# A change to a kernel

A Trainium2 kernel in raw Bass. Each change is traced through the code before it is run; then its result is given, and at the end why.

## The inputs

From the reference program:

~~~python
D_MODEL = 1024
BATCH = 1
SEQ = 256
DEPTH = 1
CHUNK = 64
Q_BLOCK = 128
DSA_HEADS = 8
DSA_HEAD_DIM = D_MODEL // DSA_HEADS
IDX_HEADS = 8
IDX_DIM = 64
IDX_TOPK_MAX = 256
GLA_HEADS = 4
GLA_DK = D_MODEL // 2 // GLA_HEADS
GLA_DV = D_MODEL // GLA_HEADS
GATE_RANK = 16
GATE_TAU = 16.0
N_EXPERTS = 32
TOP_K = 4
D_FF = D_MODEL
SWIGLU_LIMIT = 7.0
SWIGLU_ALPHA = 1.702
EXPERT_BLOCK = 128
EPS = 1e-6
IN_SIZES = (DSA_HEADS * DSA_HEAD_DIM, DSA_HEADS * DSA_HEAD_DIM, DSA_HEADS * DSA_HEAD_DIM,
            IDX_HEADS * IDX_DIM, IDX_DIM, IDX_HEADS,
            GLA_HEADS * GLA_DK, GLA_HEADS * GLA_DK, GLA_HEADS * GLA_DV, GLA_HEADS * GLA_DV,
            GATE_RANK, D_MODEL, D_MODEL)
IN_WIDTH = sum(IN_SIZES)
kernel_name = 'hybrid_dsa_gla_moe_adaln_block'
_drawn_inputs = setup_inputs
def setup_inputs(seed: int = 0) -> dict:
    key = jax.random.key(seed)
    ks = jax.random.split(key, 24)
    D = D_MODEL
    def nrm(k, shape, scale):
        return jax.random.normal(k, shape, jnp.float32) * scale
    return {
        'x': nrm(ks[0], (BATCH, SEQ, D), 1.0),
        'c': nrm(ks[1], (BATCH, D), 1.0),
        'w_ada': nrm(ks[2], (DEPTH, D, 6 * D), D ** -0.5),
        'b_ada': nrm(ks[3], (DEPTH, 6 * D), 0.02),
        'norm1_g': 1.0 + nrm(ks[4], (DEPTH, D), 0.02),
        'w_in': nrm(ks[5], (DEPTH, D, IN_WIDTH), D ** -0.5),
        'w_gate_lr': nrm(ks[6], (DEPTH, GATE_RANK, GLA_HEADS * GLA_DK), GATE_RANK ** -0.5),
        'b_gate': nrm(ks[7], (DEPTH, GLA_HEADS * GLA_DK), 0.1),
        'gla_norm_g': 1.0 + nrm(ks[8], (DEPTH, GLA_DV), 0.02),
        'w_branch_a': nrm(ks[9], (DEPTH, DSA_HEADS * DSA_HEAD_DIM, D), (DSA_HEADS * DSA_HEAD_DIM) ** -0.5),
        'w_branch_b': nrm(ks[10], (DEPTH, GLA_HEADS * GLA_DV, D), (GLA_HEADS * GLA_DV) ** -0.5),
        'w_out': nrm(ks[11], (DEPTH, D, D), D ** -0.5),
        'norm2_g': 1.0 + nrm(ks[12], (DEPTH, D), 0.02),
        'router_w': nrm(ks[13], (DEPTH, D, N_EXPERTS), D ** -0.5),
        'router_b': nrm(ks[14], (DEPTH, N_EXPERTS), 0.01),
        'w_gate_up': nrm(ks[15], (DEPTH, N_EXPERTS, D, 2 * D_FF), D ** -0.5),
        'b_gate_up': nrm(ks[16], (DEPTH, N_EXPERTS, 2 * D_FF), 0.02),
        'w_down': nrm(ks[17], (DEPTH, N_EXPERTS, D_FF, D), D_FF ** -0.5),
        'b_down': nrm(ks[18], (DEPTH, N_EXPERTS, D), 0.02),
        'final_g': 1.0 + nrm(ks[19], (D,), 0.02),
    }
def setup_inputs(seed=0):
    import zlib
    import numpy as np
    out = dict(_drawn_inputs(seed))
    spreads = {}
    factors = {'gla_norm_g': 3.889,
     'b_gate_up': 6.732,
     'b_down': 8.0,
     'final_g': 7.897,
     'router_b': 3.764}
    for name, (base, spread) in spreads.items():
        noise = np.random.default_rng([zlib.crc32(name.encode()), seed]).standard_normal(out[name].shape)
        drawn = base * np.exp(spread * noise) if base else spread * noise
        out[name] = __import__('jax').numpy.asarray(drawn.astype(out[name].dtype))
    for name, factor in factors.items():
        out[name] = (out[name] * factor).astype(out[name].dtype)
    return out
~~~

## The kernel

This version passes the check below. Parts that the changes do not touch are left out, as marked.

~~~python
import itertools
import math
from contextlib import ExitStack
import concourse.bass as bass
from concourse import mybir
F32 = mybir.dt.float32
I32 = mybir.dt.int32
BF16 = mybir.dt.bfloat16
ALU = mybir.AluOpType
ACT = mybir.ActivationFunctionType
AX = mybir.AxisListType
ds = bass.ds
P = 128
# ... lines 14 to 16 left out
GATE_TAU = 16.0
TOP_K = 4
# ... lines 19 to 24 left out
SLOTS = 64
PLAN = (
# ... lines 27 to 39 left out
    + [("gm2", "A"), ("gm3", "A"), ("ab2", "V"), ("wa0", "V"), ("wa1", "V"), ("ab3", "V")]
    + [("wa2", "V"), ("wa3", "V"), ("ab4", "V"), ("wb0", "V"), ("wb1", "V"), ("ab5", "V")]
    + [("wb2", "V"), ("wb3", "V"), ("ab6", "V"), ("wo0", "V"), ("wo2", "V"), ("ab7", "V"), ("wo1", "V"), ("wo3", "V")]
    + [("hh0", "A"), ("hh1", "A"), ("rp0", "A"), ("rl0", "V"), ("hh2", "A"), ("hh3", "A"), ("rp1", "A"), ("rl1", "V"), ("rt", "V"), ("te", "V"), ("wt", "A")]
)
# ... lines 45 to 51 stand in the diff
    + [("qi", 0, "qi1"), ("qa", 0, "qa1"), ("qa", 1, "qa3"), ("qb", 0, "qb1"), ("kb", 0, "kb1"), ("ka", 0, "ka1"),
       ("ka", 1, "ka3"), ("vb", 0, "vb1"), ("vb", 1, "vb3"), ("va", 0, "va1"), ("va", 1, "va3"), ("gb", 0, "gb1"),
       ("gb", 1, "gb3")]
    + [p for r, (kind, c) in enumerate((k, c) for k in ("ga", "gm", "wa", "wb") for c in range(2))
       for p in ((kind, c, f"{kind}{2 * c + 1}"), ("ada", 4 + r, f"sum{r}"))]
    + [("wo", 0, "wo1"), ("wo", 1, "wo3")]
)
PIECE_NO = {(kind, c): n for n, (kind, c, _) in enumerate(PIECES)}
def hybrid_block(nc, x, c, w_ada, b_ada, norm1_g, w_in, w_gate_lr, b_gate, gla_norm_g, w_branch_a, w_branch_b, w_out,
                 norm2_g, router_w, router_b, w_gate_up, b_gate_up, w_down, b_down, final_g, out):
    _, T, D = x.shape
    TT, KT = T // P, D // P
    H = D // P
    IH = 8
    GH = 4
    DV = D // GH
    NCH = T // CHUNK
    RANK = w_gate_lr.shape[1]
    E = w_gate_up.shape[1]
    MAXB = E + T * TOP_K // SLOTS
    NP2 = 4
    assert TT == 2 and KT == 8 and D // GH // 2 == P and w_gate_lr.shape[2] == GH * P and E == 32
    sizes = dict(qa=D, ka=D, va=D, qi=IH * IDX_DIM, ki=IDX_DIM, wi=IH, qb=GH * P, kb=GH * P, vb=D, gb=D, lr=RANK, ga=D, gm=D)
# ... lines 75 to 83 left out
    with ExitStack() as ctx:
        KB = 1024
        base = 16512
        def sb(name, at_kb, shape, dt=F32):
            return nc.alloc_sbuf_tensor_at(name, shape, dt, offset=base + int(at_kb * KB))
        def sem(name):
            return ctx.enter_context(nc.semaphore(name))
        piece = [sb(f"piece{i}", 16 * i, [P, KT, 512]) for i in range(NP2)]
        gu_slot = [sb(f"gu_slot{j}", 8 * j, [P, 2048]) for j in range(8)]
        dn_slot = [sb(f"dn_slot{j}", 64 + 8 * j, [P, 2, D]) for j in range(4)]
        bd = sb("bd", 96, [E, D])
        bias3 = sb("bias3", 100, [3 * E, 2 * D], BF16)
        vb = sb("vb", 64, [P, TT, D])
# ... lines 97 to 101 left out
        S = [None, sb("S1", 72, [P, GH * DV]), sb("S2", 84, [P, GH * DV]), sb("S3", 92, [P, GH * DV])]
# ... lines 103 to 109 left out
        xs = sb("xs", 104, [P, TT, D])
# ... lines 111 to 143 left out
        fgb = sb("fgb", 190, [P, D])
        ident = sb("ident", 194, [P, P])
        ones = sb("ones", 194.5, [P, P])
        inv32 = sb("inv32", 195, [P, P])
        stack = sb("stack", 197.0, [P, 32])
        before = sb("before", 195.5, [P, P])
# ... lines 150 to 179 left out
        rs = small("rs", [P, 8])
        rt_a = small("rt_a", [P, 8])
        rt_b = small("rt_b", [P, 8])
# ... lines 183 to 186 left out
        chosen = sb("chosen", 185.5, [P, TT, E])
        eexp = sb("eexp", 185.75, [P, TT, E])
        wts = sb("wts", 186, [P, TT, E])
        slot_id = sb("slot_id", 186.25, [P, TT, E])
        blocks = sb("blocks", 186.5, [P, E])
        blk_t = sb("blk_t", 186.75, [P, E])
        cum = sb("cum", 187, [P, E])
# ... lines 194 to 200 stand in the diff
        rpart = sb("rpart", 152, [P, T])
        eof = small("eof", [1, MAXB + 1])
        need_w = small("need_w", [1, MAXB + 1])
        table_e = small("table_e", [1, MAXB + 1], I32)
        table_w = small("table_w", [1, MAXB + 1], I32)
# ... lines 206 to 208 left out
        expert_no = small("expert_no", [3 * E, 1])
        of_block = small("of_block", [3 * E, MAXB + 1])
        primer = small("primer", [P, 14])
        usedf = small("usedf", [1, E])
        iota = small("iota", [P, SLOTS])
# ... lines 214 to 219 stand in the diff
        sig = sb("sig", 134, [P, 512])
        ucl = sb("ucl", 136, [P, 512])
        act_t = sb("act_t", 138, [P, 512])
        actT = sb("actT", 140, [P, 4, P])
        ysb = sb("ysb", 142, [P, 512])
        sel = sb("sel", 144, [P, TT, SLOTS])
        selw = sb("selw", 144.5, [P, TT, 2, SLOTS])
        selwT = sb("selwT", 145.5, [P, T])
        wT = sb("wT", 147, [E, T])
        esel = sb("esel", 148, [3 * E, SLOTS], BF16)
        final = sb("final", 0, [P, TT, D])
        junk2 = sb("junk2", 132, [P, D])
        bank = [ctx.enter_context(nc.psum_tensor(f"bank{i}", [P, 512], F32)) for i in range(8)]
        sum_bank = [[bank[6], bank[7]], [bank[0], bank[1]]]
        gu_bank = [bank[4], bank[5]]
        x_bank, a_bank = bank[2], bank[3]
        tile_full = sem("tile_full")
        out_act = sem("out_act")
        out_dve = sem("out_dve")
        piece_in = [sem(f"piece_in{i}") for i in range(NP2)]
        x_in, wsm_in, wgl_in, late_in = (sem(n) for n in ("x_in", "wsm_in", "wgl_in", "late_in"))
        param_in, param_full, param_out = (sem(n) for n in ("param_in", "param_full", "param_out"))
        g2_in, fg_in, brow_in = sem("g2_in"), sem("fg_in"), sem("brow_in")
        modq_ready = sem("modq_ready")
        pool_step, dve_step, act_step = sem("pool_step"), sem("dve_step"), sem("act_step")
        consts_ready = sem("consts_ready")
        gain1_ready = sem("gain1_ready")
        csig_ready, silc_ready, xss_ready, xvar_ready, xroot_ready, xn_ready = (
            sem(n) for n in ("csig_ready", "silc_ready", "xss_ready", "xvar_ready", "xroot_ready", "xn_ready"))
        softp_ready, gsum_ready, gexp_ready, gdiff_ready, gdec_ready, kd_ready = (
            sem(n) for n in ("softp_ready", "gsum_ready", "gexp_ready", "gdiff_ready", "gdec_ready", "kd_ready"))
        rel_used, at_masked, s_ready = sem("rel_used"), sem("at_masked"), sem("s_ready")
        nmx_ready, exp_ready, prob_ready, gsig_ready = sem("nmx_ready"), sem("exp_ready"), sem("prob_ready"), sem("gsig_ready")
        oss_ready, ovar_ready, oroot_ready, yb_ready = (sem(n) for n in ("oss_ready", "ovar_ready", "oroot_ready", "yb_ready"))
        merged_ready, x2_ready, x2ss_ready, x2var_ready, x2root_ready, h2_ready = (
            sem(n) for n in ("merged_ready", "x2_ready", "x2ss_ready", "x2var_ready", "x2root_ready", "h2_ready"))
        eofc_ready = sem("eofc_ready")
        rneg_ready, rexp_ready, chosen_ready, wts_ready, tables_ready = (
            sem(n) for n in ("rneg_ready", "rexp_ready", "chosen_ready", "wts_ready", "tables_ready"))
        gu_in = [sem(f"gu_in{j}") for j in range(8)]
        dn_in = [sem(f"dn_in{j}") for j in range(4)]
        bgu_in, bd_in = sem("bgu_in"), sem("bd_in")
# ... lines 262 to 268 stand in the diff
        gu_full, gcl_ready, ucl_ready, sig_ready, gs_ready, act_ready = (
# ... lines 270 to 276 stand in the diff
        def tile(name):
            return bank[NUMBER[name] % 8]
        def wait_tile(eng, name):
            eng.wait_ge(tile_full, NUMBER[name] + 1)
        def wait_read(eng, name):
# ... lines 282 to 285 left out
        def wait_out(eng, name):
            eng.wait_ge(out_act if TAKER[name] == "A" else out_dve, OUT_COUNT[name])
        class Steps:
            def __init__(self, eng, own):
                self.eng, self.own, self.count, self.last = eng, own, {}, None
            def __call__(self, ins, signal=None):
# ... lines 292 to 294 left out
                self.last = (signal, self.count[signal.name])
            def settle(self):
                self.eng.wait_ge(*self.last)
        block = ctx.enter_context(nc.Block())
        @block.sync
        def _(sp):
            def load_expert_piece(e, j):
                if j < 8:
                    sp.dma_start(gu_slot[j][:], w_gate_up[0, e, j * P:(j + 1) * P, :] if isinstance(e, int) else
                                 w_gate_up[0, ds(e, 1), j * P:(j + 1) * P, :].rearrange("a p n -> p (a n)")).then_inc(gu_in[j], 16)
                else:
                    i = j - 8
                    rows = slice(2 * i * P, 2 * (i + 1) * P)
                    sp.dma_start(dn_slot[i][:].rearrange("p r n -> p (r n)"),
                                 w_down[0, e, rows, :].rearrange("(p r) n -> p (r n)", r=2) if isinstance(e, int) else
                                 w_down[0, ds(e, 1), rows, :].rearrange("a (p r) n -> p (a r n)", r=2)).then_inc(dn_in[i], 16)
            for n, (kind, i, last) in enumerate(PIECES):
                if n >= NP2:
                    wait_read(sp, PIECES[n - NP2][2])
                sp.dma_start(piece[n % NP2][:], piece_source(kind, i)).then_inc(piece_in[n % NP2], 16)
                if n == 3:
                    sp.dma_start(wsm[:, :, 0:96], columns(w_in, col["ki"], 96)).then_inc(wsm_in, 16)
                    sp.dma_start(wsm[:, :, 96:P], columns(w_in, col["lr"], 32)).then_inc(wsm_in, 16)
                if n == 4:
                    sp.dma_start(wgl[:], w_gate_lr[0]).then_inc(wgl_in, 16)
                if n == 7:
                    sp.dma_start(gng[:], gla_norm_g[0:1, :].to_broadcast([P, DV])).then_inc(late_in, 16)
                    sp.dma_start(wr[:], router_w[0].rearrange("(k p) n -> p k n", p=P)).then_inc(late_in, 16)
                    sp.dma_start(rb[:], router_b[0:1, :]).then_inc(late_in, 16)
                if kind in ("wa", "wb"):
                    wait_tile(sp, "o3")
                    load_expert_piece(0, 8 + 2 * (kind == "wb") + i)
            for j in range(8):
                user = [last for n, (_, _, last) in enumerate(PIECES) if n % NP2 == j // 2][-1]
                wait_read(sp, user)
                load_expert_piece(0, j)
            sp.wait_ge(tables_ready, 1)
            with sp.Fori(1, E) as e:
                free = sp.value_load(table_used[0:1, ds(e, 1)], min_val=1, max_val=MAXB + 1)
                for j in range(12):
                    here, used = (gu_in[j], gu_used[j]) if j < 8 else (dn_in[j - 8], (dn_used + [y_full])[j - 8])
                    sp.wait_ge(here, 16 * e)
# ... lines 337 to 345 stand in the diff
        def _(pool):
            step = Steps(pool, pool_step)
            step(nc.gpsimd.memset(ident[:], 0.0))
            step(nc.gpsimd.memset(ones[:], 1.0))
            step(nc.gpsimd.memset(inv32[:], 1.0 / 32))
            step(nc.gpsimd.memset(stack[:], 0.0))
            step(nc.gpsimd.iota(iota[:], [[1, SLOTS]], base=0, channel_multiplier=0, allow_small_or_imprecise_dtypes=True))
            step.settle()
            step(nc.gpsimd.affine_select(out=ident[:], in_=ident[:], compare_op=ALU.not_equal, fill=1.0, base=0,
                                         pattern=[[-1, P]], channel_multiplier=1))
            for q in range(4):
                v = stack[32 * q:32 * q + 32, :]
                step.settle()
                step(nc.gpsimd.affine_select(out=v, in_=v, compare_op=ALU.not_equal, fill=1.0, base=0,
                                             pattern=[[-1, 32]], channel_multiplier=1))
            step.settle()
            step(nc.gpsimd.affine_select(out=before[:], in_=ones[:], compare_op=ALU.is_gt, fill=0.0, base=0,
                                         pattern=[[1, P]], channel_multiplier=-1))
            step(nc.gpsimd.memset(reset[:], 1.0))
            step.settle()
# ... lines 366 to 372 left out
            pool.dma_start(sc2g[:], norm2_g[0:1, :].to_broadcast([P, D])).then_inc(g2_in, 16)
            for part, dst in ((2, gt1), (3, sh2), (5, gt2), (4, fgb)):
                pool.dma_start(dst[:], b_ada[0:1, part * D:(part + 1) * D].to_broadcast([P, D])).then_inc(brow_in, 16)
# ... lines 376 to 378 left out
            pool.dma_start(bd[:], b_down[0]).then_inc(bd_in, 16)
            wait_out(pool, "ab5")
            pool.dma_start(fgb[:], final_g.rearrange("(a n) -> a n", a=1).to_broadcast([P, D])).then_inc(fg_in, 16)
            step(nc.gpsimd.iota(steps8[:], [[SLOTS, T // SLOTS]], base=0, channel_multiplier=0,
                                allow_small_or_imprecise_dtypes=True))
            step.settle()
            step(nc.gpsimd.memset(steps8[:, 0:1], -1.0))
            for i in range(3):
                step(nc.gpsimd.iota(expert_no[E * i:E * (i + 1), :], [[0, 1]], base=0, channel_multiplier=1,
                                    allow_small_or_imprecise_dtypes=True))
                step.settle()
            step(nc.gpsimd.iota(number[:], [[0, 1]], base=0, channel_multiplier=1,
                                allow_small_or_imprecise_dtypes=True), numbers_ready)
            wait_out(pool, "ab7")
            pool.wait_ge(h2_ready, 4)
            for q in range(2):
                step.settle()
                step(nc.gpsimd.tensor_copy(gt2q[64 * q:64 * q + 64, :], gt2[64 * q:64 * q + 64, 512 * q:512 * q + 512]), gate_ready)
# ... lines 397 to 408 stand in the diff
            A = nc.scalar.activation
            act.dma_start(param_rows[0:KT, :], c[0].rearrange("(k p) -> k p", p=P)).then_inc(param_in, 16)
            act.dma_start(param_rows[KT:3 * KT, :], b_ada[0, 0:2 * D].rearrange("(k p) -> k p", p=P)).then_inc(param_in, 16)
            act.dma_start(param_rows[3 * KT:4 * KT, :], norm1_g[0].rearrange("(k p) -> k p", p=P)).then_inc(param_in, 16)
            act.dma_start(param_rows[4 * KT:4 * KT + GH, :], b_gate[0].rearrange("(h p) -> h p", p=P)).then_inc(param_in, 16)
            act.dma_start(xs[:], x[0].rearrange("(t p) n -> p t n", p=P)).then_inc(x_in, 16)
            def take(name, *ops):
                wait_tile(act, name)
                for n, (o, i, f, kw) in enumerate(ops):
# ... lines 418 to 423 left out
            step(A(params[:], bank[7][:, 0:4 * KT + GH], ACT.Copy), param_out)
            step.settle()
            step(A(csig[:], ccol, ACT.Sigmoid), csig_ready)
            act.wait_ge(x_in, 16)
            for t in range(TT):
                step(A(xn[:, t, :], xs[:, t, :], ACT.Square, accum_out=sq[:, t:t + 1]), xss_ready)
            act.wait_ge(xvar_ready, 1)
            step(A(root[:, 0:TT], sqe[:, 0:TT], ACT.Sqrt), xroot_ready)
            for i in range(4):
                take(f"ada{i}", (modp[i][:], tile(f"ada{i}")[:], ACT.Copy, {}))
            act.wait_ge(gain1_ready, 1)
            take("xT1", *[(hT[:, k, 0:P], tile("xT1")[:, (k % 4) * P:(k % 4 + 1) * P], ACT.Identity,
                           dict(scale=gain1[:, k:k + 1], bias=shift1[:, k:k + 1])) for k in range(4, 8)])
            take("small", (kiT[0:64, :], tile("small")[0:64, 0:T], ACT.Copy, {}),
                 (kiT[64:P, :], tile("small")[0:64, 0:T], ACT.Copy, {}),
                 (wiT[:], tile("small")[64:64 + IH, 0:T], ACT.Copy, dict(scale=float(IH) ** -0.5)),
                 (lrT[:], tile("small")[96:96 + RANK, 0:T], ACT.Copy, {}))
            for i in range(2):
                take(f"qi{i}", (qiT[:, 2 * i:2 * i + 2, :].rearrange("p a b -> p (a b)"), tile(f"qi{i}")[:], ACT.Copy,
                                dict(scale=IDX_DIM ** -0.5)))
            take("wi", (wis[:].rearrange("p t h -> p (t h)"), tile("wi")[:, 0:TT * IH], ACT.Copy, {}))
# ... lines 445 to 447 left out
            step.settle()
            step(A(softp[:], z[:], ACT.Abs))
            step.settle()
            step(A(softp[:], softp[:], ACT.Exp, scale=-1.0))
            step.settle()
            step(A(softp[:], softp[:], ACT.Ln, bias=1.0), softp_ready)
            def take_qk(dst, kind, i):
                take(f"{kind}{i}", (dst[:, 2 * i:2 * i + 2, :].rearrange("p a b -> p (a b)"), tile(f"{kind}{i}")[:], ACT.Copy, {}))
# ... lines 456 to 471 left out
            step(A(decay[:].rearrange("p h n -> p (h n)"), gsum[:].rearrange("p h n -> p (h n)"), ACT.Exp,
                   scale=1.0 / GATE_TAU), gdec_ready)
# ... lines 474 to 519 left out
            for i in range(4):
                wait_tile(act, f"o{i}")
                for j in range(2):
                    step(A(ojunk[:], tile(f"o{i}")[:, j * DV:(j + 1) * DV], ACT.Square,
                           accum_out=sq[:, 2 * i + j:2 * i + j + 1]), oss_ready)
# ... lines 525 to 554 left out
            def take_partial(t):
                take(f"rp{t}", (rpart[:, t * P:(t + 1) * P], tile(f"rp{t}")[:, 0:P], ACT.Copy, {}))
# ... lines 557 to 568 left out
            step(A(warm[:, 1:2], ident[:, 0:1], ACT.Exp))
            for t in range(TT):
                act.wait_ge(rneg_ready, t + 1)
                step(A(eexp[:, t, :], lg[:, t, 0:E], ACT.Exp, bias=nr8[:, t:t + 1]), rexp_ready)
            act.wait_ge(gath_full, 1)
            step(A(gx[:], x_bank[:], ACT.Copy), gx_out)
            act.wait_ge(gxT_full, 1)
            step(A(xg[:].rearrange("p j s -> p (j s)"), x_bank[:], ACT.Copy), xg_out)
            take("wt", (wT[:], tile("wt")[0:E, 0:T], ACT.Copy, {}))
            act.wait_ge(tables_ready, 1)
            nb = act.value_load(table_n[0:1, 0:1], min_val=1, max_val=MAXB)
            with act.Fori(0, nb) as g:
                g1_ = act.snap(g + 1)
                g2_ = act.snap(g + 2)
                act.wait_ge(gu_full, g1_)
                A(sig[:], gu_bank[0][:], ACT.Sigmoid, scale=ALPHA).then_inc(sig_ready, 1)
                act.wait_ge(gath_full, g2_)
                A(gx[:], x_bank[:], ACT.Copy).then_inc(gx_out, 1)
                act.wait_ge(actT_full, g1_)
                A(actT[:].rearrange("p c s -> p (c s)"), a_bank[:], ACT.Copy).then_inc(actT_out, 1)
                act.wait_ge(gxT_full, g2_)
                A(xg[:].rearrange("p j s -> p (j s)"), x_bank[:], ACT.Copy).then_inc(xg_out, 1)
                act.wait_ge(selwT_full, g1_)
                act.wait_ge(sc_full, g1_)
                A(selwT[:], gu_bank[1][:, 0:T], ACT.Copy).then_inc(selw_out, 1)
            step(A(warm[:, 0:1], ident[:, 0:1], ACT.Sqrt))
            for t in range(TT):
                for q in range(2):
                    act.wait_ge(add_done, 2 * t + q + 1)
                    step.settle()
                    step(A(junk2[:, 0:512], xs[:, t, 512 * q:512 * q + 512], ACT.Square, accum_out=sq[:, 2 * q + t:2 * q + t + 1]),
                         fss_ready)
# ... lines 601 to 609 stand in the diff
            step = Steps(dve, dve_step)
            def chain(ins, signal=None):
                step(ins, signal)
                step.settle()
            def inverse_root(n, count, seen, var_ready, root_ready, first=0, done=None):
                c_ = slice(first, first + n)
                dve.wait_ge(*seen)
                chain(V.tensor_scalar(sqe[:, c_], sq[:, c_], 1.0 / count, EPS, ALU.mult, ALU.add), var_ready)
                dve.wait_ge(root_ready, 1 if n > 1 else first + 1)
                chain(V.reciprocal(rt_a[:, c_], root[:, c_]))
                chain(V.tensor_tensor(rt_b[:, c_], rt_a[:, c_], rt_a[:, c_], ALU.mult))
                chain(V.tensor_tensor(rt_b[:, c_], rt_b[:, c_], sqe[:, c_], ALU.mult))
                chain(V.tensor_scalar(rt_b[:, c_], rt_b[:, c_], -0.5, 1.5, ALU.mult, ALU.add))
                chain(V.tensor_tensor(rs[:, c_], rt_a[:, c_], rt_b[:, c_], ALU.mult), done)
# ... lines 624 to 626 left out
            inverse_root(TT, D, (xss_ready, TT), xvar_ready, xroot_ready)
            for t in range(TT):
                step(V.tensor_scalar(xn[:, t, :], xs[:, t, :], rs[:, t:t + 1], None, ALU.mult), xn_ready)
            chain(V.tensor_scalar(bcol[:, KT:2 * KT], bcol[:, KT:2 * KT], 1.0, None, ALU.add))
            wait_tile(dve, "colA")
            step(V.tensor_tensor(shift1[:], tile("colA")[:, 0:KT], bcol[:, 0:KT], ALU.add))
            chain(V.tensor_tensor(gain1[:, 0:4], tile("colA")[:, KT:KT + 4], bcol[:, KT:KT + 4], ALU.add), out_dve)
            chain(V.tensor_tensor(gain1[:, 0:4], gain1[:, 0:4], g1[:, 0:4], ALU.mult))
            def take_xT(i):
                t, half = divmod(i, 2)
                wait_tile(dve, f"xT{i}")
                for j in range(4):
                    k = 4 * half + j
                    step(V.tensor_scalar(hT[:, k, t * P:(t + 1) * P], tile(f"xT{i}")[:, j * P:(j + 1) * P],
                                         gain1[:, k:k + 1], shift1[:, k:k + 1], ALU.mult, ALU.add), out_dve if j == 3 else None)
# ... lines 642 to 644 left out
            chain(V.tensor_tensor(gain1[:, 4:8], tile("colB")[:, 0:4], bcol[:, KT + 4:2 * KT], ALU.add), out_dve)
# ... lines 646 to 650 left out
            chain(V.tensor_tensor_scan(G[:], reset[:], z[:], 0.0, ALU.mult, ALU.add))
# ... lines 652 to 769 left out
            def take_sum(r):
                cols_ = slice(512 * (r % 2), 512 * (r % 2) + 512)
# ... lines 772 to 789 left out
            def take_wo(i):
# ... lines 791 to 795 left out
                cols_ = slice(512 * cc, 512 * cc + 512)
                step(V.tensor_tensor(h2[:, t, cols_], xv, sc2g[:, cols_], ALU.mult))
            def second_norm(t):
# ... lines 799 to 801 left out
                for half in range(2):
                    cols_ = slice(512 * half, 512 * half + 512)
                    step(V.scalar_tensor_tensor(h2[:, t, cols_], h2[:, t, cols_], rs[:, t:t + 1], sh2[:, cols_],
                                                ALU.mult, ALU.add), h2_ready)
            def weigh(r):
# ... lines 807 to 812 left out
                for k in range(1, KT):
                    chain(V.scalar_tensor_tensor(dst[:], w[:, k, :], csig[:, k:k + 1], dst[:], ALU.mult, ALU.add),
# ... lines 815 to 821 left out
            chain(V.tensor_scalar(bgu[:, D:2 * D], bgu[:, D:2 * D], 1.0, None, ALU.add))
# ... lines 823 to 849 left out
            second_norm(0)
            take_wo(1)
            take_wo(3)
            second_norm(1)
            for n, s_ in enumerate(gu_used + dn_used + [y_full]):
# ... lines 855 to 860 stand in the diff
                chain(V.tensor_copy(lg[:, t, 0:E], tile(f"rl{t}")[:, 0:E]), out_dve)
                chain(V.max(r8[:, t, :], lg[:, t, 0:E]))
                step(V.tensor_scalar(nr8[:, t:t + 1], r8[:, t, 0:1], -1.0, None, ALU.mult), rneg_ready)
                chain(V.memset(r8[:, t, TOP_K:8], PAD))
                chain(V.match_replace(lgw[:, t, :], r8[:, t, :], lg[:, t, :], GONE))
                step(V.tensor_scalar(chosen[:, t, :], lgw[:, t, 0:E], GONE, None, ALU.is_equal), chosen_ready)
            wait_tile(dve, "rt")
            for t in range(TT):
                step(V.scalar_tensor_tensor(first_slot[:, t:t + 1], tile("rt")[:, t * E:t * E + 1], 1.0, chosen[:, t, 0:1],
                                            ALU.add, ALU.mult))
            step.settle()
            for t in range(TT):
                ins = V.tensor_scalar(sel[:, t, :], iota[:], 1.0, first_slot[:, t:t + 1], ALU.add, ALU.is_equal)
            ins.then_inc(sel_ready, 1)
            counts = tile("rt")[:, TT * E:TT * E + E]
            dve.wait_ge(numbers_ready, 1)
            chain(V.tensor_tensor(over[:], counts.unsqueeze(2).to_broadcast([P, E, T // SLOTS]),
                                  steps8[:].unsqueeze(1).to_broadcast([P, E, T // SLOTS]), ALU.is_gt))
            chain(V.tensor_reduce(blocks[:], over[:], AX.X, ALU.add))
            chain(V.tensor_tensor_scan(cum[:], ones[:, 0:E], blocks[:], 0.0, ALU.mult, ALU.add))
            chain(V.tensor_scalar(le[:], cum[0:MAXB + 1, :], number[0:MAXB + 1, :], None, ALU.is_le))
# ... lines 882 to 899 stand in the diff
            step(V.tensor_copy(table_e[:], eof[:]))
            step(V.tensor_scalar(need_w[:], eof[:], 16.0, 16.0, ALU.mult, ALU.add))
            chain(V.tensor_scalar(usedf[:], cumx[0:1, :], 1.0, None, ALU.add))
# ... lines 903 to 915 stand in the diff
                ins.then_inc(selw_ready, 1)
            select_weights(0, slice(0, 1))
            dve.wait_ge(gate_ready, 3)
            nb = dve.value_load(table_n[0:1, 0:1], min_val=1, max_val=MAXB)
            with dve.Fori(0, nb) as g:
                g1_ = dve.snap(g + 1)
                e = dve.value_load(table_e[0:1, ds(g + 1, 1)], min_val=0, max_val=E - 1)
                dve.wait_ge(gath_full, g1_)
                dve.wait_ge(selw_ready, g1_)
                V.tensor_scalar(iota[:], iota[:], float(SLOTS), None, ALU.add).then_inc(iota_ready, 1)
                dve.wait_ge(iota_ready, g1_)
                select(e)
                dve.wait_ge(gu_full, g1_)
                V.tensor_scalar(ucl[:], gu_bank[1][:], LIMIT + 1.0, 1.0 - LIMIT, ALU.min, ALU.max).then_inc(ucl_ready, 1)
                dve.wait_ge(sig_ready, g1_)
                V.scalar_tensor_tensor(gcl[:], gu_bank[0][:], LIMIT, sig[:], ALU.min, ALU.mult).then_inc(gs_ready, 1)
                dve.wait_ge(gs_ready, g1_)
                V.scalar_tensor_tensor(act_t[:], gcl[:], GATE_MOST, ucl[:], ALU.min, ALU.mult).then_inc(act_ready, 1)
                dve.wait_ge(selwT_full, g1_)
# ... lines 935 to 951 stand in the diff
            filled = [0]
            def begin(name):
                assert PLAN[filled[0]][0] == name, (PLAN[filled[0]][0], name)
                if filled[0] >= 8:
                    wait_out(pe, PLAN[filled[0] - 8][0])
                filled[0] += 1
                return tile(name)
            def full(ins):
                ins.then_inc(tile_full, 1)
# ... lines 961 to 964 left out
            def modulation_part(name, a):
                w = arrived("ada", a)
                ps = begin(name)
                for r in range(2):
                    for q in range(4):
                        k = 4 * r + q
                        ins = M(ps[32 * q:32 * q + 32, :], silc[:, k, :], w[:, k, :], start=(r == 0), stop=(r == 1),
                                tile_position=(0, 32 * q))
                full(ins)
            def by_feature(kind, c, src):
                w = arrived(kind, c)
                for j in range(2):
                    ps = begin(f"{kind}{2 * c + j}")
                    for f in range(2):
                        for k in range(KT):
                            a = (2 * j + f) * P
                            ins = M(ps[:, f * T:(f + 1) * T], w[:, k, a:a + P], src[:, k, :], start=(k == 0), stop=(k == KT - 1))
                    full(ins)
            def by_token(kind, c, src):
                w = arrived(kind, c)
                for t in range(TT):
                    ps = begin(f"{kind}{2 * c + t}")
                    for k in range(KT):
                        ins = M(ps[:], src[:, k, t * P:(t + 1) * P], w[:, k, :], start=(k == 0), stop=(k == KT - 1))
                    full(ins)
            def transposes(name, src, t, half):
                ps = begin(name)
                for j in range(4):
                    a = (4 * half + j) * P
                    ins = nc.tensor.transpose(ps[:, j * P:(j + 1) * P], src[:, t, a:a + P], ident[:])
                full(ins)
            pe.wait_ge(consts_ready, 1)
            pe.wait_ge(param_in, 64)
            nc.tensor.transpose(bank[7][:, 0:4 * KT + GH], param_rows[:], ident[0:4 * KT + GH, 0:4 * KT + GH]).then_inc(param_full, 1)
# ... lines 999 to 1173 left out
            def add_parts(r):
                ps = begin(f"ab{r}")
                pe.wait_ge(modq_ready, r + 1)
                full(M(ps[:], ones[:], modq[r % 2][:], start=True, stop=True))
# ... lines 1178 to 1191 left out
            for t in range(TT):
                for c in range(2):
                    w = arrived("wo", c)
                    ps = begin(f"wo{2 * c + t}")
                    for k in range(KT):
                        ins = M(ps[:], mergedT[:, k, t * P:(t + 1) * P], w[:, k, :], start=(k == 0), stop=(k == KT - 1))
                    full(ins)
# ... lines 1199 to 1201 left out
            for t in range(TT):
# ... lines 1203 to 1205 left out
                ps = begin(f"rp{t}")
                for r in range(2):
                    wait_out(pe, f"hh{2 * t + r}")
                    for q in range(4):
                        k = 4 * r + q
                        ins = M(ps[32 * q:32 * q + 32, 0:P], wr[:, k, :], h2T[:, k, t * P:(t + 1) * P], start=(r == 0), stop=(r == 1))
                full(ins)
                ps = begin(f"rl{t}")
                M(ps[:, 0:E], ones[0:1, :], rb[:], start=True, stop=False)
                wait_out(pe, f"rp{t}")
                full(M(ps[:, 0:E], rpart[:, t * P:(t + 1) * P], stack[:], start=False, stop=True))
            ps = begin("rt")
            pe.wait_ge(chosen_ready, 1)
            M(ps[:, 0:E], before[:], chosen[:, 0, :], start=True, stop=True)
            M(ps[:, E:3 * E], ones[:], chosen[:, 0:1, :].to_broadcast([P, 2, E]), start=True, stop=False)
# ... lines 1221 to 1228 stand in the diff
                        if also is not None and t == 0 and q == 0:
                            ins.then_inc(also, 1)
                ins.then_inc(gath_full, 1)
            def gather_transposes(into):
                for j in range(4):
# ... lines 1234 to 1243 stand in the diff
            pe.wait_ge(wts_ready, TT)
            for t in range(TT):
                ins = nc.tensor.transpose(ps[0:E, t * P:(t + 1) * P], wts[:, t, :], ident[:])
            full(ins)
            def scatter(t, last=False):
                for q in range(2):
# ... lines 1250 to 1260 stand in the diff
            wait_out(pe, "te")
            with pe.Fori(0, nb) as g:
                g1_ = pe.snap(g + 1)
# ... lines 1264 to 1270 stand in the diff
                    for u in range(2):
                        for q in range(2):
                            cols_ = slice(1024 * u + 512 * q, 1024 * u + 512 * q + 512)
                            ins = M(gu_bank[u][64 * q:64 * q + 64, :], xg[:, k % 4, 64 * (k // 4):64 * (k // 4) + 64],
                                    gu_slot[k][:, cols_], start=(k == 0), stop=(k == KT - 1))
                    ins.then_inc(gu_used[k] if k < KT - 1 else gu_full, 1)
                    if k == 0:
                        for u in range(2):
                            for q in range(2):
                                cols_ = slice(1024 * u + 512 * q, 1024 * u + 512 * q + 512)
                                M(gu_bank[u][64 * q:64 * q + 64, :], esel[:], bias3[:, cols_], start=False, stop=False)
                pe.wait_ge(sel_ready, g2_)
                gather(x_bank, gu_used[KT - 1])
# ... lines 1284 to 1289 stand in the diff
                pe.wait_ge(act_ready, g1_)
                for j in range(4):
                    ins = nc.tensor.transpose(a_bank[:, j * P:(j + 1) * P], act_t[:].rearrange("p (i m r) -> p i r m", i=2, r=2)[:, j // 2, j % 2, :], ident[:])
                ins.then_inc(actT_full, 1)
                pe.wait_ge(gx_out, g2_)
                gather_transposes(x_bank)
                scatter(1).then_inc(sc_full, 1)
                pe.wait_ge(actT_out, g1_)
                for f in range(KT):
                    if f % 2 == 0:
                        pe.wait_ge(dn_in[f // 2], landed)
                    for q in range(2):
                        ins = M(a_bank[64 * q:64 * q + 64, :], actT[:, f % 4, 64 * (f // 4):64 * (f // 4) + 64],
# ... lines 1303 to 1312 stand in the diff
    import numpy as np
    import concourse.bacc as bacc
    from concourse.bass_utils import run_bass_kernel_spmd
    nc = bacc.Bacc("TRN2", target_bir_lowering=False, num_devices=1)
    arrays, args = {}, []
# ... lines 1318 to 1325 left out
~~~

## The check

Each version is built for the chip and then run in the instruction-level simulator with its race detector on. The run must end, and the outputs must be finite and agree with the reference within bounds. A version can fail by a data race, a semaphore race, a deadlock, NaN or inf, wrong values, a read of memory that it has not written, or a refusal by the build. The simulator fills memory that was never written with NaN and refuses most reads of bytes that still belong to an earlier tile.

## Change 1, to the kernel above

~~~diff
--- before.py
+++ after.py
@@ -45,7 +45,7 @@
 NUMBER = {name: n for n, (name, _) in enumerate(PLAN)}
 TAKER = dict(PLAN)
 FIRST = ["ada0", "ada1", "ada2", "colA", "xT0", "xT2", "ada3", "colB", "xT1", "xT3"]
-TAKEN = [(name, TAKER[name]) for name in FIRST] + PLAN[10:]
+TAKEN = [(name, TAKER[name]) for name in FIRST] + PLAN[10:-3] + [(name, TAKER[name]) for name in ("te", "rt", "wt")]
 OUT_COUNT = {name: 1 + sum(1 for _, w in TAKEN[:n] if w == who) for n, (name, who) in enumerate(TAKEN)}
 PIECES = (
     [("ada", i, f"ada{i}") for i in range(4)]
@@ -194,7 +194,7 @@
         cumx = sb("cumx", 187.25, [P, E])
         le = sb("le", 187.5, [MAXB + 1, E])
         eofc = sb("eofc", 187.75, [MAXB + 1, 1])
-        eofw = sb("eofw", 149, [MAXB + 1, 3 * E])
+        eofw = sb("eofw", 149.5, [MAXB + 1, 3 * E])
         first_slot = small("first_slot", [P, TT])
         steps8 = small("steps8", [P, T // SLOTS])
         over = sb("over", 188.25, [P, E, T // SLOTS])
@@ -214,6 +214,8 @@
         warm = small("warm", [P, 2])
         param_rows = sb("param_rows", 144, [4 * KT + GH, P])
         gt2q = sb("gt2q", 176, [P, 512])
+        weighed = sb("weighed", 140, [P, D])
+        zrow = sb("zrow", 148.25, [1, 512], BF16)
         xg = sb("xg", 128, [P, 4, P])
         gx = sb("gx", 130, [P, 512])
         gcl = sb("gcl", 132, [P, 512])
@@ -262,7 +264,7 @@
         gu_used = [sem(f"gu_used{j}") for j in range(8)]
         dn_used = [sem(f"dn_used{j}") for j in range(3)]
         bias3_ready = sem("bias3_ready")
-        gate_ready, final_ready, scaled_act, scaled_dve = (sem(n) for n in ("gate_ready", "final_ready", "scaled_act", "scaled_dve"))
+        gate_ready, esel_ready, scaled_act, scaled_dve = (sem(n) for n in ("gate_ready", "esel_ready", "scaled_act", "scaled_dve"))
         sel_ready, gath_full, gx_out, gxT_full, xg_out = (
             sem(n) for n in ("sel_ready", "gath_full", "gx_out", "gxT_full", "xg_out"))
         selw_ready, selwT_full, selw_out = sem("selw_ready"), sem("selwT_full"), sem("selw_out")
@@ -270,7 +272,7 @@
             sem(n) for n in ("gu_full", "gcl_ready", "ucl_ready", "sig_ready", "gs_ready", "act_ready"))
         actT_full, actT_out, y_full, y_out, sc_full = (
             sem(n) for n in ("actT_full", "actT_out", "y_full", "y_out", "sc_full"))
-        numbers_ready = sem("numbers_ready")
+        numbers_ready, zrow_ready = sem("numbers_ready"), sem("zrow_ready")
         iota_ready, add_done, last_full = sem("iota_ready"), sem("add_done"), sem("last_full")
         fss_ready, fvar_ready, froot_ready, rs_ready, stored = (
             sem(n) for n in ("fss_ready", "fvar_ready", "froot_ready", "rs_ready", "stored"))
@@ -337,9 +339,9 @@
                     sp.wait_ge(used, free)
                     load_expert_piece(e, j)
             for t in range(TT):
-                for q, scaled in enumerate((scaled_dve, scaled_act)):
+                for q in range(2):
                     cols_ = slice(512 * q, 512 * q + 512)
-                    sp.wait_ge(scaled, t + 1)
+                    sp.wait_ge(scaled_dve if t else scaled_act, q + 1)
                     sp.dma_start(out[0, t * P:(t + 1) * P, cols_], final[:, t, cols_]).then_inc(stored, 16)
             sp.wait_ge(stored, 32 * TT)
         @block.gpsimd
@@ -397,12 +399,6 @@
             pool.wait_ge(bd_in, 16)
             step.settle()
             step(nc.gpsimd.tensor_tensor(bd[:], bd[:], gt2[0:E, :], ALU.mult), gate_ready)
-            pool.wait_ge(fg_in, 16)
-            pool.wait_ge(gu_in[0], 16 * E)
-            for t in range(TT):
-                pool.wait_ge(add_done, 2 * t + 2)
-                step.settle()
-                step(nc.gpsimd.tensor_tensor(final[:, t, :], xs[:, t, :], fgb[:], ALU.mult), final_ready)
         @block.scalar
         def _(act):
             step = Steps(act, act_step)
@@ -601,9 +597,9 @@
             act.wait_ge(fvar_ready, 1)
             step(A(root[:, 0:TT], sqe[:, 0:TT], ACT.Sqrt), froot_ready)
             act.wait_ge(rs_ready, 1)
-            for t in range(TT):
-                act.wait_ge(final_ready, t + 1)
-                step(A(final[:, t, 512:D], final[:, t, 512:D], ACT.Copy, scale=rs[:, t:t + 1]), scaled_act)
+            for q in range(2):
+                cols_ = slice(512 * q, 512 * q + 512)
+                step(A(final[:, 0, cols_], weighed[:, cols_], ACT.Copy, scale=rs[:, 0:1]), scaled_act)
         @block.vector
         def _(dve):
             V = nc.vector
@@ -855,6 +851,7 @@
                 step(V.memset(primer[:, n:n + 1], 0.0), s_)
             step(V.memset(selwT[:], 0.0), selw_out)
             step(V.memset(ysb[:], 0.0), y_out)
+            step(V.memset(zrow[:], 0.0), zrow_ready)
             step(V.memset(lg[:, :, E:E + TOP_K], PAD))
             for t in range(TT):
                 wait_tile(dve, f"rl{t}")
@@ -882,18 +879,6 @@
             chain(V.tensor_reduce(eofc[:], le[:], AX.X, ALU.add))
             step(V.tensor_copy(eofw[:], eofc[:].to_broadcast([MAXB + 1, 3 * E])), eofc_ready)
             chain(V.tensor_tensor(cumx[:], cum[:], blocks[:], ALU.subtract))
-            for t in range(TT):
-                chain(V.scalar_tensor_tensor(slot_id[:, t, :], cumx[:], float(SLOTS), tile("rt")[:, t * E:(t + 1) * E],
-                                             ALU.mult, ALU.add), out_dve if t == 1 else None)
-                chain(V.scalar_tensor_tensor(slot_id[:, t, :], slot_id[:, t, :], 1.0, chosen[:, t, :], ALU.add, ALU.mult))
-                chain(V.tensor_scalar(slot_id[:, t, :], slot_id[:, t, :], -1.0, None, ALU.add))
-            for t in range(TT):
-                dve.wait_ge(rexp_ready, t + 1)
-                step.settle()
-                chain(V.scalar_tensor_tensor(wts[:, t, :], eexp[:, t, :], 1.0, chosen[:, t, :], ALU.mult, ALU.mult,
-                                             accum_out=rt_a[:, t:t + 1]))
-                chain(V.reciprocal(rt_b[:, t:t + 1], rt_a[:, t:t + 1]))
-                chain(V.tensor_scalar(wts[:, t, :], wts[:, t, :], rt_b[:, t:t + 1], None, ALU.mult), wts_ready)
             wait_tile(dve, "te")
             step(V.tensor_scalar(of_block[:], tile("te")[0:3 * E, 0:MAXB + 1], expert_no[:], None, ALU.is_equal))
             chain(V.tensor_scalar(eof[:], tile("te")[0:1, 0:MAXB + 1], float(E - 1), None, ALU.min), out_dve)
@@ -903,13 +888,27 @@
             step(V.tensor_copy(table_w[:], need_w[:]))
             step(V.tensor_copy(table_used[:], usedf[:]))
             chain(V.tensor_copy(table_n[:], cum[0:1, E - 1:E]), tables_ready)
+            step(V.tensor_scalar(esel[:], ones[0:3 * E, 0:SLOTS], of_block[:, 0:1], None, ALU.mult), esel_ready)
+            for t in range(TT):
+                dve.wait_ge(rexp_ready, t + 1)
+                step.settle()
+                chain(V.scalar_tensor_tensor(wts[:, t, :], eexp[:, t, :], 1.0, chosen[:, t, :], ALU.mult, ALU.mult,
+                                             accum_out=rt_a[:, t:t + 1]))
+                chain(V.reciprocal(rt_b[:, t:t + 1], rt_a[:, t:t + 1]))
+                chain(V.tensor_scalar(wts[:, t, :], wts[:, t, :], rt_b[:, t:t + 1], None, ALU.mult), wts_ready)
+            for t in range(TT):
+                chain(V.scalar_tensor_tensor(slot_id[:, t, :], cumx[:], float(SLOTS), tile("rt")[:, t * E:(t + 1) * E],
+                                             ALU.mult, ALU.add), out_dve if t == 1 else None)
+                chain(V.scalar_tensor_tensor(slot_id[:, t, :], slot_id[:, t, :], 1.0, chosen[:, t, :], ALU.add, ALU.mult))
+                chain(V.tensor_scalar(slot_id[:, t, :], slot_id[:, t, :], -1.0, None, ALU.add))
             def select(e):
                 for t in range(TT):
                     ins = V.tensor_scalar(sel[:, t, :], iota[:], slot_id[:, t, ds(e, 1)], None, ALU.is_equal)
                 ins.then_inc(sel_ready, 1)
             def select_weights(e, g):
                 one = slice(0, 1) if isinstance(e, int) else ds(e, 1)
-                V.tensor_scalar(esel[:], ones[0:3 * E, 0:SLOTS], of_block[:, g], None, ALU.mult)
+                if not isinstance(e, int):
+                    V.tensor_scalar(esel[:], ones[0:3 * E, 0:SLOTS], of_block[:, g], None, ALU.mult).then_inc(esel_ready, 1)
                 for t in range(TT):
                     ins = V.tensor_scalar(selw[:, t, :, :], iota[:].unsqueeze(1).to_broadcast([P, 2, SLOTS]),
                                           slot_id[:, t, one], wts[:, t, one], ALU.is_equal, ALU.mult)
@@ -935,17 +934,21 @@
                 select_weights(e, ds(g + 1, 1))
                 dve.wait_ge(y_full, dve.snap(g + 2))
                 V.tensor_tensor(ysb[:], a_bank[:], gt2q[:], ALU.mult).then_inc(y_out, 1)
+            dve.wait_ge(gu_in[0], 16 * E)
             for t in range(TT):
                 dve.wait_ge(last_full, t + 1)
                 for q in range(2):
                     cols_ = slice(512 * q, 512 * q + 512)
                     step(V.tensor_tensor(xs[:, t, cols_], sum_bank[t][q][:], xs[:, t, cols_], ALU.add), add_done)
+            dve.wait_ge(fg_in, 16)
+            step(V.tensor_tensor(weighed[:], xs[:, 0, :], fgb[:], ALU.mult))
             dve.wait_ge(fss_ready, 2 * TT)
             chain(V.tensor_tensor(sq[:, 0:TT], sq[:, 0:TT], sq[:, TT:2 * TT], ALU.add))
             inverse_root(TT, D, (fss_ready, 2 * TT), fvar_ready, froot_ready, done=rs_ready)
-            for t in range(TT):
-                dve.wait_ge(final_ready, t + 1)
-                step(V.tensor_scalar(final[:, t, 0:512], final[:, t, 0:512], rs[:, t:t + 1], None, ALU.mult), scaled_dve)
+            for q in range(2):
+                cols_ = slice(512 * q, 512 * q + 512)
+                step(V.scalar_tensor_tensor(final[:, 1, cols_], xs[:, 1, cols_], rs[:, 1:2], fgb[:, cols_], ALU.mult, ALU.mult),
+                     scaled_dve)
         @block.tensor
         def _(pe):
             M = nc.tensor.matmul
@@ -1221,8 +1224,10 @@
             pe.wait_ge(chosen_ready, 2)
             M(ps[:, E:2 * E], before[:], chosen[:, 1, :], start=False, stop=False)
             full(M(ps[:, 2 * E:3 * E], ones[:], chosen[:, 1, :], start=False, stop=True))
-            def gather(into, also=None):
+            def gather(into, also=None, between=None):
                 for t in range(TT):
+                    if t == 1 and between is not None:
+                        between()
                     for q in range(2):
                         ins = M(into[64 * q:64 * q + 64, :], sel[:, t, :], h2[:, t, 512 * q:512 * q + 512],
                                 start=(t == 0), stop=(t == TT - 1))
@@ -1234,10 +1239,11 @@
                     ins = nc.tensor.transpose(into[:, j * P:(j + 1) * P], gx[:, j * P:(j + 1) * P], ident[:])
                 ins.then_inc(gxT_full, 1)
             pe.wait_ge(sel_ready, 1)
-            gather(x_bank)
-            ps = begin("te")
-            pe.wait_ge(eofc_ready, 1)
-            full(M(ps[0:3 * E, 0:MAXB + 1], eofw[:], ident[0:MAXB + 1, 0:MAXB + 1], start=True, stop=True))
+            def expert_of_block():
+                ps = begin("te")
+                pe.wait_ge(eofc_ready, 1)
+                full(M(ps[0:3 * E, 0:MAXB + 1], eofw[:], ident[0:MAXB + 1, 0:MAXB + 1], start=True, stop=True))
+            gather(x_bank, between=expert_of_block)
             pe.wait_ge(gx_out, 1)
             gather_transposes(x_bank)
             ps = begin("wt")
@@ -1250,11 +1256,13 @@
                     ins = M(sum_bank[t][q][:], selwT[64 * q:64 * q + 64, t * P:(t + 1) * P], ysb[64 * q:64 * q + 64, :],
                             start=False, stop=last)
                 return ins
-            pe.wait_ge(gate_ready, 3)
-            wait_out(pe, "wt")
-            for t in range(TT):
+            def bias_rows(t):
                 for q in range(2):
-                    M(sum_bank[t][q][:], wT[:, t * P:(t + 1) * P], bd[:, 512 * q:512 * q + 512], start=True, stop=False)
+                    M(sum_bank[t][q][:], wT[:, t * P:(t + 1) * P], bd[:, 512 * q:512 * q + 512], start=False, stop=False)
+            pe.wait_ge(zrow_ready, 1)
+            for t in range(TT):
+                for q in range(2):
+                    M(sum_bank[t][q][:], zrow[0:1, 0:P], zrow[:], start=True, stop=False)
             pe.wait_ge(bias3_ready, 1)
             pe.wait_ge(tables_ready, 1)
             nb = pe.value_load(table_n[0:1, 0:1], min_val=1, max_val=MAXB)
@@ -1264,7 +1272,7 @@
                 g2_ = pe.snap(g + 2)
                 landed = pe.value_load(table_w[0:1, ds(g, 1)], min_val=16, max_val=16 * E)
                 pe.wait_ge(xg_out, g1_)
-                pe.wait_ge(selw_ready, g1_)
+                pe.wait_ge(esel_ready, g1_)
                 pe.wait_ge(selw_out, g1_)
                 for k in range(KT):
                     pe.wait_ge(gu_in[k], landed)
@@ -1284,6 +1292,7 @@
                 pe.wait_ge(y_out, g1_)
                 scatter(0)
                 pe.wait_ge(ucl_ready, g1_)
+                pe.wait_ge(selw_ready, g1_)
                 for t in range(TT):
                     ins = nc.tensor.transpose(gu_bank[1][:, t * P:(t + 1) * P], selw[:, t, :, :].rearrange("p a s -> p (a s)"), ident[:])
                 ins.then_inc(selwT_full, 1)
@@ -1303,10 +1312,14 @@
                                 dn_slot[f // 2][:, f % 2, 512 * q:512 * q + 512], start=(f == 0), stop=(f == KT - 1))
                     if f % 2 == 1:
                         ins.then_inc(dn_used[f // 2] if f < KT - 1 else y_full, 1)
+            pe.wait_ge(gate_ready, 3)
+            wait_out(pe, "wt")
+            bias_rows(0)
             pe.wait_ge(selw_out, pe.snap(nb + 1))
             pe.wait_ge(y_out, pe.snap(nb + 1))
-            for t in range(TT):
-                scatter(t, last=True).then_inc(last_full, 1)
+            scatter(0, last=True).then_inc(last_full, 1)
+            bias_rows(1)
+            scatter(1, last=True).then_inc(last_full, 1)
 _INS = ['x', 'c', 'w_ada', 'b_ada', 'norm1_g', 'w_in', 'w_gate_lr', 'b_gate', 'gla_norm_g', 'w_branch_a', 'w_branch_b',
         'w_out', 'norm2_g', 'router_w', 'router_b', 'w_gate_up', 'b_gate_up', 'w_down', 'b_down', 'final_g']
 def kernel(**inputs):
~~~

### Trace

1. Hunks in order.
- `TAKEN`: the last three takers become te, rt, wt. This alters the `out_dve` counts of te and rt.
- `eofw` moves from 149 to 149.5 KiB.
- New `weighed` at 140 KiB, [P, D] F32, 4 KiB. New `zrow` at 148.25 KiB, [1, 512] BF16, 1 KiB.
- Semaphores: `final_ready` goes, `esel_ready` and `zrow_ready` come.
- SP stores: t=0 waits on `scaled_act`, t=1 on `scaled_dve`.
- Pool: the `final` multiply is removed, with its waits on `fg_in`, `gu_in[0]` and `add_done`.
- ACT: writes `final[:, 0]` from `weighed`.
- DVE: memset of `zrow`; slot_id and wts move behind the tables; first `esel` is separate; the tail computes `weighed` and `final[:, 1]`.
- PE: te sits inside the first gather; sum banks open with zero matmuls; the bias rows move to the end; `wait_out(pe, "wt")` and `gate_ready` move behind the loop; the loop waits on `esel_ready` first and `selw_ready` later.

2. `TAKEN` order. DVE now takes te (`chain(... eof ...), out_dve`) and afterwards rt (slot_id, t == 1). This agrees with the list. wt is ACT's and stays last there. The counts close.

3. Space. `esel` is 64 BF16 = 128 bytes, 148 to 148.125. `zrow` is 148.25 to 149.25. `eofw` is 96 x 4 = 384 bytes, 149.5 to 149.875. `wT` ends at 148. These are disjoint. `weighed` is 140 to 144, over `actT` (140 to 142) and `ysb` (142 to 144). Its write stands behind `last_full` 2, which PE raises after its last reads of both. That closes.

4. Could `final` hit a landing weight? It covers 0 to 8 KiB, which is `gu_slot[0]`. DVE waits `gu_in[0]` at 16*E, the total of E loads, before the tail. ACT writes after `rs_ready`, which DVE raises later still. Stores wait 1 and 2 on each scaled semaphore. Closed.

5. The first gather: matmuls t=0 into bank 2, te into its own bank, matmuls t=1 into bank 2. te waits `eofc_ready`, which DVE reaches from rt, chosen and numbers without any gather output. No cycle. A group in another bank does not clear bank 2's bits.

6. `esel`: one increment before the loop, one per trip. Trip g=0 waits 1, g=1 waits 2. The loop rewrite follows `selwT_full` g+1, which PE raises after reading `esel` at k == 0 of that trip. Closed. `selw_ready` still precedes the selw transposes.

7. Zero opening. `zrow[0:1, 0:P]` against `zrow[:]` with start=True sets the bits over 128 partitions x 512 columns with zeros. Later writes with start=False accumulate, and `bias_rows` adds before the final scatter of each t. Arithmetic is right. `ysb` and `selwT` are zero in the first trip. Values close, provided the banks are free.

8. Are they free? `sum_bank` is banks 6, 7, 0, 1. The old code had `wait_out(pe, "wt")` in front of their first writes and of the loop. Now PE runs: wt transposes, `pe.wait_ge(zrow_ready, 1)`, four zero matmuls, `bias3_ready`, `tables_ready`, `wait_out(pe, "te")`, the loop. In the first trip it waits `xg_out` 1, `esel_ready` 1, `selw_out` 1 and `gu_in[0]`, then writes banks 4 and 5.
ACT reads wt with `take("wt", (wT[:], tile("wt")...` after the copy that raises `xg_out`. So `xg_out` 1 is given before the wt read. `selw_out` 1 comes from the DVE memset. `zrow_ready`, `esel_ready` and `tables_ready` are DVE's and do not depend on the wt read.

9. Which bank holds wt? The head of `PLAN` is left out, so b is taken case by case; te is b-1 and rt is b-2, modulo 8.
- b in {0, 1, 6, 7}: a zero matmul writes the bank ACT is reading, with no wait on ACT.
- b in {4, 5}: the first-trip gate/up matmuls write it with no wait that covers ACT's read. With b=4, rt would also be bank 2, under the first gather while `counts` is still to be read.
- b=3 is the only case ordered by `act_ready` (which needs `sig_ready`, given after ACT's wt copy). But te would then be bank 2, and even the earlier code wrote te right after the gather into bank 2 with no wait on `gx_out`.
- b=2: wt's transposes would overwrite bank 2 before ACT's `xg` copy, since `begin("wt")` waits only on rp0.
The last two, and b=4, would have broken the passing kernel. So b is among 0, 1, 5, 6, 7, and in each one PE writes wt's bank with nothing ordering it after ACT's read.

10. The same question for rt: its last DVE read is now in slot_id, after `wts_ready`. PE passes `wts_ready`, writes the zero rows and may enter the loop on `esel_ready` 1, also raised before slot_id. For b=0, rt is bank 6; for b=1, bank 7; for b=6, bank 4; for b=7, bank 5: each is written while the slot_id read is outstanding. For b=5, rt is bank 3, first written after `act_ready` of the DVE loop, so that case closes; wt in bank 5 remains open. The Trainium skill's PSUM page says two engines on one bank and quadrant at once give a collision, and asks for a guard by bank.

11. The DVE tail. The adds `step(V.tensor_tensor(xs[:, t, cols_], ...), add_done)` are followed by waits on `last_full` 2 and `fg_in`, then `step(V.tensor_tensor(weighed[:], xs[:, 0, :], fgb[:], ALU.mult))`. Does any wait cover the adds for t=0? `last_full` is PE's and `fg_in` a DMA's; `settle` is not called. The old Pool reader had `pool.wait_ge(add_done, 2 * t + 2)`. Two DVE adds lie between producer and reader, so stale data on the chip is doubtful: the skill's VectorE page says one intervening op removed it. It also says DRAIN does not make a same-engine read after write safe. In the loop, `act_t` reads `ucl` behind a wait on the later `gs_ready`; here no DVE completion is waited for. A second unordered pair.

12. `final[:, 1]` reads `xs[:, 1]` after `fss_ready` 4, which implies `add_done` 4. `weighed` reaches ACT through the later `chain` count on `dve_step` and `rs_ready`. Both close.

13. Weighing. No deadlock or illegal operand appears. Met first is the PSUM bank of wt (and of rt for most placements), written by PE without the old wait for its reader; the unwaited read of `xs[:, 0]` follows at the tail. Overwritten wt would give wrong values on some schedules, but the unordered access is met earlier. The forecast is a data race.

Verdict before the run: it fails with a data race (chance of passing: 9 in 100).

### Result

The version failed with a data race.

~~~text
PsumBankConflict: PSUM bank conflict (core 0): PE WRITE(bank5) and the earlier Activation READ(bank5) both use PSUM bank 5, partitions 0-31, and nothing orders them: the earlier instruction is Activation instruction #131 and engine PE is only synchronized with Activation instructions through #130.
Prior Instruction I-744 : ACT Activation wait:S[tile_full]>=118 out=[dt.float32@wT_208_set:[[256, 32], [1, 256]]] in=[dt.float32@bank5_set:[[512, 32], [1, 256]], 0, 1, 0] func=ActivationFunctionType.Copy  update:S[out_act]++1
Current Instruction I-2745 :  PE Matmult out=[dt.float32@bank5_set:[[512, 64], [1, 512]]] in=[dt.float32@gu_slot0_53_set+1024:[[2048, 128], [1, 512]], dt.float32@xg_197_set:[[512, 128], [1, 64]]] start_tensor_calc=True stop_tensor_calc=False tile_size=(128, 64) tile_position=(0, 0) 
~~~

## Trying a fix

Steps 8 and 9 found this fault: wt is in bank 5, which is `gu_bank[1]`. I-744 is ACT's `wT` copy, Activation #131; I-2745 is PE's gate/up matmul, which knows Activation only through #130. The moved `wait_out(pe, "wt")` must stand before the loop. Step 11's unwaited `xs` read is mended too.

~~~diff
--- before.py
+++ after.py
@@ -942,4 +942,5 @@
                     step(V.tensor_tensor(xs[:, t, cols_], sum_bank[t][q][:], xs[:, t, cols_], ALU.add), add_done)
             dve.wait_ge(fg_in, 16)
+            step.settle()
             step(V.tensor_tensor(weighed[:], xs[:, 0, :], fgb[:], ALU.mult))
             dve.wait_ge(fss_ready, 2 * TT)
@@ -1268,4 +1269,5 @@
             nb = pe.value_load(table_n[0:1, 0:1], min_val=1, max_val=MAXB)
             wait_out(pe, "te")
+            wait_out(pe, "wt")
             with pe.Fori(0, nb) as g:
                 g1_ = pe.snap(g + 1)
@@ -1314,5 +1316,4 @@
                         ins.then_inc(dn_used[f // 2] if f < KT - 1 else y_full, 1)
             pe.wait_ge(gate_ready, 3)
-            wait_out(pe, "wt")
             bias_rows(0)
             pe.wait_ge(selw_out, pe.snap(nb + 1))
~~~

PE now passes ACT's wt read before any write of bank 5. That copy needs only transposes PE has already issued, so no cycle arises. te in bank 4 is waited for, and rt in bank 3 is covered by `act_ready`. The settle waits for `add_done` 4, whose adds need only `last_full`. The bias rows still come before each final scatter. What remains is an overlap of `zrow` or `weighed` with a left-out tensor; a pass is likely. Chance of passing: 85 in 100.

The patched version passed the check.

The run confirms that the early wait removes the conflict, though not on a chip. It cures the fault, but the first trip gives up its overlap with ACT's `wt` copy. "must stand before the loop" is too strong: a wait before bank 5's first write there would do. The settle, untested alone, waits for four adds where two suffice. "need only `last_full`" is false: `dve.wait_ge(gu_in[0], 16 * E)` precedes them.

## Why change 1 failed

Two engines' accesses to one PSUM bank and quadrant need an order, whatever name each gives the bank. The rule comes from the message, and the Trainium skill's PSUM page agrees: a collision raises an error, and colliding reads mostly return wrong data. On a chip, a matmul that lands before the read also overwrites `wt`. Before the change, `wait_out(pe, "wt")` stood ahead of the loop and kept the gate/up matmuls behind ACT's read; the change moved it behind the loop, and no other wait ahead of the first trip's gate/up matmuls covered that read.

The trace in hindsight. Steps 8 and 9 decided it. Step 9 handled the left-out head of `PLAN` by cases; the result settles b = 5, with `te` in bank 4 and `rt` in bank 3. That also closes step 10's doubt: bank 3 is first written behind `act_ready`, after the `slot_id` reads. Step 11's unwaited read of `xs[:, 0]` for `weighed` was met by no run; the patched version orders it with `step.settle()`, and its pass does not show whether the check would have refused the read without it.

To carry over. When a wait for a tile's reader is moved later, find every use of that tile's PSUM bank, under any name, by an engine other than the reader's between the old place and the new one, and check that some other wait covers the read. The tile's own copy being needed late does not free its bank early.
